# Reordering of the second block's input-projection matmuls, norm spreads and depthwise-conv taps on TensorE and VectorE

A Trainium2 kernel in raw Bass, reviewed for correctness before it was run.

## The reference

~~~python
import jax, jax.numpy as jnp
from jax import lax
import numpy as np
D_MODEL = 1024
BATCH = 1
SEQ = 512
DEPTH = 1
D_MIX = 1024
POOL_WINDOWS = (2, 4, 8, 16)
POOL_WIDTH = 512
POOL_GROUP = POOL_WIDTH // len(POOL_WINDOWS)
N_HEADS = 8
N_KV_HEADS = 2
HEAD_DIM = 64
ATTN_WIDTH = N_HEADS * HEAD_DIM
KV_WIDTH = N_KV_HEADS * HEAD_DIM
N_IDX_HEADS = 8
IDX_DIM = 64
TOPK_MAX = 256
ROPE_THETA = 10000.0
Q_BLOCK = 128
EPS = 1e-6
SPLITS = (POOL_WIDTH, POOL_WIDTH, ATTN_WIDTH, KV_WIDTH, KV_WIDTH, ATTN_WIDTH,
          N_IDX_HEADS * IDX_DIM, IDX_DIM, N_IDX_HEADS)
D_IN_PROJ = 2888
def rms_norm(x, w):
    xf = x.astype(jnp.float32)
    y = xf * lax.rsqrt(jnp.mean(xf * xf, axis=-1, keepdims=True) + EPS)
    return (y * w.astype(jnp.float32)).astype(x.dtype)
def rope(x, pos):
    d = x.shape[-1]
    half = d // 2
    freqs = ROPE_THETA ** (-jnp.arange(half, dtype=jnp.float32) / half)
    ang = pos.astype(jnp.float32)[:, None] * freqs[None, :]
    cos = jnp.cos(ang)[None, :, None, :]
    sin = jnp.sin(ang)[None, :, None, :]
    xf = x.astype(jnp.float32)
    x1, x2 = xf[..., :half], xf[..., half:]
    out = jnp.concatenate([x1 * cos - x2 * sin, x2 * cos + x1 * sin], axis=-1)
    return out.astype(x.dtype)
def pool_mixer(u, w_pool, pool_scale):
    B, S, _ = u.shape
    ug = u.reshape(B, S, len(POOL_WINDOWS), POOL_GROUP).astype(jnp.float32)
    cs = jnp.cumsum(ug, axis=1)
    n_avail = jnp.arange(1, S + 1)
    means = []
    for g, w in enumerate(POOL_WINDOWS):
        csg = cs[:, :, g]
        lag = jnp.pad(csg, ((0, 0), (w, 0), (0, 0)))[:, :S]
        cnt = jnp.minimum(n_avail, w).astype(jnp.float32)[None, :, None]
        means.append((csg - lag) / cnt)
    pooled = jnp.stack(means, axis=2) - ug
    mixed = jnp.einsum('bsgc,gcd->bsgd', pooled, w_pool.astype(jnp.float32))
    mixed = mixed.reshape(B, S, POOL_WIDTH) * pool_scale.astype(jnp.float32)
    return mixed.astype(u.dtype)
def dsa_attention(q, k, v, q_idx, k_idx, w_idx):
    B, S = q.shape[0], q.shape[1]
    nb = S // Q_BLOCK
    k_top = min(TOPK_MAX, S // 4)
    grp = N_HEADS // N_KV_HEADS
    key_pos = jnp.arange(S)
    kf_idx = k_idx.astype(jnp.float32)
    def to_blocks(a):
        return jnp.moveaxis(a.reshape(B, nb, Q_BLOCK, *a.shape[2:]), 1, 0)
    def one_block(args):
        blk, qb, qib, wb = args
        q_pos = blk * Q_BLOCK + jnp.arange(Q_BLOCK)
        logits = jnp.einsum('bqhd,bsd->bqhs', qib.astype(jnp.float32), kf_idx) * (IDX_DIM ** -0.5)
        score = jnp.einsum('bqhs,bqh->bqs', jax.nn.relu(logits),
                           wb.astype(jnp.float32)) * (N_IDX_HEADS ** -0.5)
        causal = key_pos[None, :] <= q_pos[:, None]
        score = jnp.where(causal[None], score, -jnp.inf)
        _, sel = lax.top_k(score, k_top)
        valid = sel <= q_pos[None, :, None]
        k_sel = jax.vmap(lambda kk, ii: kk[ii])(k, sel)
        v_sel = jax.vmap(lambda vv, ii: vv[ii])(v, sel)
        qg = qb.reshape(B, Q_BLOCK, N_KV_HEADS, grp, HEAD_DIM).astype(jnp.float32)
        s = jnp.einsum('bqhgd,bqkhd->bqhgk', qg, k_sel.astype(jnp.float32)) * (HEAD_DIM ** -0.5)
        s = jnp.where(valid[:, :, None, None, :], s, -jnp.inf)
        p = jax.nn.softmax(s, axis=-1)
        o = jnp.einsum('bqhgk,bqkhd->bqhgd', p, v_sel.astype(jnp.float32))
        return o.reshape(B, Q_BLOCK, ATTN_WIDTH).astype(q.dtype)
    out = lax.map(one_block, (jnp.arange(nb), to_blocks(q), to_blocks(q_idx), to_blocks(w_idx)))
    return jnp.moveaxis(out, 0, 1).reshape(B, S, ATTN_WIDTH)
def first_inputs(seed: int = 0) -> dict:
    key = jax.random.key(seed)
    ks = jax.random.split(key, 12)
    f32 = jnp.float32
    x = jax.random.normal(ks[0], (BATCH, SEQ, D_MODEL), f32)
    c = jax.random.normal(ks[1], (BATCH, D_MODEL), f32)
    norm_w = 1.0 + 0.1 * jax.random.normal(ks[2], (DEPTH, D_MODEL), f32)
    w_ada = jax.random.normal(ks[3], (DEPTH, D_MODEL, 3 * D_MODEL), f32) * D_MODEL ** -0.5
    b_ada = 0.01 * jax.random.normal(ks[4], (DEPTH, 3 * D_MODEL), f32)
    w_in = jax.random.normal(ks[5], (DEPTH, D_MODEL, D_IN_PROJ), f32) * D_MODEL ** -0.5
    q_norm_w = 1.0 + 0.1 * jax.random.normal(ks[6], (DEPTH, HEAD_DIM), f32)
    k_norm_w = 1.0 + 0.1 * jax.random.normal(ks[7], (DEPTH, HEAD_DIM), f32)
    w_pool = jax.random.normal(ks[8], (DEPTH, len(POOL_WINDOWS), POOL_GROUP, POOL_GROUP), f32) * POOL_GROUP ** -0.5
    pool_scale = 1.0 + 0.1 * jax.random.normal(ks[9], (DEPTH, POOL_WIDTH), f32)
    w_out = jax.random.normal(ks[10], (DEPTH, D_MIX, D_MODEL), f32) * D_MIX ** -0.5
    return {"x": x, "c": c, "norm_w": norm_w, "w_ada": w_ada, "b_ada": b_ada,
            "w_in": w_in, "q_norm_w": q_norm_w, "k_norm_w": k_norm_w,
            "w_pool": w_pool, "pool_scale": pool_scale, "w_out": w_out}
def first_block(x, c, norm_w, w_ada, b_ada, w_in, q_norm_w, k_norm_w, w_pool, pool_scale, w_out):
    B, S, _ = x.shape
    pos = jnp.arange(S)
    split_points = [int(p) for p in np.cumsum(SPLITS)[:-1]]
    for l in range(DEPTH):
        mod = jnp.einsum('bd,de->be', jax.nn.silu(c), w_ada[l]) + b_ada[l]
        shift, scale, gate = jnp.split(mod, 3, axis=-1)
        h = rms_norm(x, norm_w[l]) * (1.0 + scale[:, None, :]) + shift[:, None, :]
        proj = jnp.einsum('bsd,de->bse', h, w_in[l])
        u_pool, g_pool, q, k, v, g_attn, qi, ki, wi = jnp.split(proj, split_points, axis=-1)
        pool_out = pool_mixer(u_pool, w_pool[l], pool_scale[l]) * jax.nn.silu(g_pool)
        q = rope(rms_norm(q.reshape(B, S, N_HEADS, HEAD_DIM), q_norm_w[l]), pos)
        k = rope(rms_norm(k.reshape(B, S, N_KV_HEADS, HEAD_DIM), k_norm_w[l]), pos)
        v = v.reshape(B, S, N_KV_HEADS, HEAD_DIM)
        qi = rope(qi.reshape(B, S, N_IDX_HEADS, IDX_DIM), pos)
        ki = rope(ki[:, :, None, :], pos)[:, :, 0, :]
        attn_out = dsa_attention(q, k, v, qi, ki, wi) * jax.nn.silu(g_attn)
        y = jnp.einsum('bse,ed->bsd', jnp.concatenate([pool_out, attn_out], axis=-1), w_out[l])
        x = x + gate[:, None, :] * y
    return x
PLE_DIM = 256
MLA_HEADS = 8
QK_NOPE_DIM = 64
QK_ROPE_DIM = 32
V_HEAD_DIM = 64
Q_LORA_RANK = 384
KV_LORA_RANK = 256
CONV_CHANNELS = 512
CONV_WIDTH = 31
MLA_WIDTH = MLA_HEADS * V_HEAD_DIM
D_MIX_2 = MLA_WIDTH + CONV_CHANNELS
IN_PROJ_DIM = Q_LORA_RANK + KV_LORA_RANK + QK_ROPE_DIM + 2 * CONV_CHANNELS
D_FF = 2816
FFN_CONV_WIDTH = 3
NORM_EPS = 1e-6
def rms_norm_2(x, g):
    xf = x.astype(jnp.float32)
    y = xf * lax.rsqrt(jnp.mean(xf * xf, axis=-1, keepdims=True) + NORM_EPS)
    return (y * g.astype(jnp.float32)).astype(x.dtype)
def layer_norm(x, g, b):
    xf = x.astype(jnp.float32)
    mu = jnp.mean(xf, axis=-1, keepdims=True)
    xc = xf - mu
    y = xc * lax.rsqrt(jnp.mean(xc * xc, axis=-1, keepdims=True) + NORM_EPS)
    return (y * g.astype(jnp.float32) + b.astype(jnp.float32)).astype(x.dtype)
def causal_depthwise_conv(x, w, b):
    k = w.shape[0]
    out = lax.conv_general_dilated(
        x, w[:, None, :].astype(x.dtype), window_strides=(1,), padding=((k - 1, 0),),
        dimension_numbers=('NWC', 'WIO', 'NWC'), feature_group_count=x.shape[-1])
    return out + b.astype(x.dtype)
def apply_rope(x, cos, sin):
    x1, x2 = jnp.split(x, 2, axis=-1)
    return jnp.concatenate([x1 * cos - x2 * sin, x1 * sin + x2 * cos], axis=-1)
def causal_mla_attention(q_nope, q_rope, k_nope, k_rope, v):
    b, s, h, _ = q_nope.shape
    nb = s // Q_BLOCK
    scale = (QK_NOPE_DIM + QK_ROPE_DIM) ** -0.5
    k_idx = jnp.arange(s)
    def to_blocks(t):
        return jnp.moveaxis(t.reshape(b, nb, Q_BLOCK, *t.shape[2:]), 1, 0)
    def block(args):
        qn, qr, start = args
        sc = (jnp.einsum('bqhd,bkhd->bhqk', qn, k_nope, preferred_element_type=jnp.float32)
              + jnp.einsum('bqhr,bkr->bhqk', qr, k_rope, preferred_element_type=jnp.float32)) * scale
        q_idx = start + jnp.arange(Q_BLOCK)
        sc = jnp.where(k_idx[None, :] <= q_idx[:, None], sc, -jnp.inf)
        pr = jax.nn.softmax(sc, axis=-1).astype(v.dtype)
        return jnp.einsum('bhqk,bkhd->bqhd', pr, v)
    starts = jnp.arange(nb) * Q_BLOCK
    out = lax.map(block, (to_blocks(q_nope), to_blocks(q_rope), starts))
    return jnp.moveaxis(out, 0, 1).reshape(b, s, h * V_HEAD_DIM)
def hybrid_mixer(xn, cos, sin, w_in, g_q_a, w_q_b, g_kv_a, w_kv_b,
                 conv_w, conv_b, conv_ln_g, conv_ln_b, w_o):
    b, s, _ = xn.shape
    proj = xn @ w_in
    o1 = Q_LORA_RANK
    o2 = o1 + KV_LORA_RANK
    o3 = o2 + QK_ROPE_DIM
    q_a, kv_a, k_rope, conv_in = jnp.split(proj, [o1, o2, o3], axis=-1)
    q = (rms_norm_2(q_a, g_q_a) @ w_q_b).reshape(b, s, MLA_HEADS, QK_NOPE_DIM + QK_ROPE_DIM)
    q_nope, q_rope = jnp.split(q, [QK_NOPE_DIM], axis=-1)
    kv = (rms_norm_2(kv_a, g_kv_a) @ w_kv_b).reshape(b, s, MLA_HEADS, QK_NOPE_DIM + V_HEAD_DIM)
    k_nope, v = jnp.split(kv, [QK_NOPE_DIM], axis=-1)
    q_rope = apply_rope(q_rope, cos[:, :, None, :], sin[:, :, None, :])
    k_rope = apply_rope(k_rope, cos, sin)
    attn = causal_mla_attention(q_nope, q_rope, k_nope, k_rope, v)
    a, gate = jnp.split(conv_in, 2, axis=-1)
    c = a * jax.nn.sigmoid(gate)
    c = causal_depthwise_conv(c, conv_w, conv_b)
    c = jax.nn.silu(layer_norm(c, conv_ln_g, conv_ln_b))
    return jnp.concatenate([attn, c], axis=-1) @ w_o
def conv_gated_ffn(xn, w_gate, w_up, dw_w, dw_b, w_down):
    g = causal_depthwise_conv(xn @ w_gate, dw_w, dw_b)
    return (jax.nn.gelu(g, approximate=True) * (xn @ w_up)) @ w_down
def second_inputs(seed: int = 0) -> dict:
    key = jax.random.key(seed)
    ks = iter(jax.random.split(key, 40))
    def w(shape, fan_in):
        return jax.random.normal(next(ks), shape, jnp.float32) * fan_in ** -0.5
    def gain(shape):
        return 1.0 + 0.05 * jax.random.normal(next(ks), shape, jnp.float32)
    def bias(shape):
        return 0.01 * jax.random.normal(next(ks), shape, jnp.float32)
    L = DEPTH
    x = jax.random.normal(next(ks), (BATCH, SEQ, D_MODEL), jnp.float32)
    p = jax.random.normal(next(ks), (DEPTH, BATCH, SEQ, PLE_DIM), jnp.float32)
    positions = jnp.broadcast_to(jnp.arange(SEQ, dtype=jnp.int32)[None, :], (BATCH, SEQ))
    return {
        "x": x,
        "p": p,
        "positions": positions,
        "g_mix_pre": gain((L, D_MODEL)),
        "w_in": w((L, D_MODEL, IN_PROJ_DIM), D_MODEL),
        "g_q_a": gain((L, Q_LORA_RANK)),
        "w_q_b": w((L, Q_LORA_RANK, MLA_HEADS * (QK_NOPE_DIM + QK_ROPE_DIM)), Q_LORA_RANK),
        "g_kv_a": gain((L, KV_LORA_RANK)),
        "w_kv_b": w((L, KV_LORA_RANK, MLA_HEADS * (QK_NOPE_DIM + V_HEAD_DIM)), KV_LORA_RANK),
        "conv_w": w((L, CONV_WIDTH, CONV_CHANNELS), CONV_WIDTH),
        "conv_b": bias((L, CONV_CHANNELS)),
        "conv_ln_g": gain((L, CONV_CHANNELS)),
        "conv_ln_b": bias((L, CONV_CHANNELS)),
        "w_o": w((L, D_MIX_2, D_MODEL), D_MIX_2),
        "g_mix_post": gain((L, D_MODEL)),
        "g_ffn_pre": gain((L, D_MODEL)),
        "w_ffn_gate": w((L, D_MODEL, D_FF), D_MODEL),
        "w_ffn_up": w((L, D_MODEL, D_FF), D_MODEL),
        "ffn_dw_w": w((L, FFN_CONV_WIDTH, D_FF), FFN_CONV_WIDTH),
        "ffn_dw_b": bias((L, D_FF)),
        "w_ffn_down": w((L, D_FF, D_MODEL), D_FF),
        "g_ffn_post": gain((L, D_MODEL)),
        "w_ple_proj": w((L, PLE_DIM, D_MODEL), PLE_DIM),
        "g_ple": gain((L, D_MODEL)),
        "w_ple_gate": w((L, D_MODEL, D_MODEL), D_MODEL),
    }
def second_block(x, p, positions, g_mix_pre, w_in, g_q_a, w_q_b, g_kv_a, w_kv_b,
              conv_w, conv_b, conv_ln_g, conv_ln_b, w_o, g_mix_post, g_ffn_pre,
              w_ffn_gate, w_ffn_up, ffn_dw_w, ffn_dw_b, w_ffn_down, g_ffn_post,
              w_ple_proj, g_ple, w_ple_gate):
    inv_freq = ROPE_THETA ** (-jnp.arange(0, QK_ROPE_DIM, 2, dtype=jnp.float32) / QK_ROPE_DIM)
    ang = positions.astype(jnp.float32)[..., None] * inv_freq
    cos = jnp.cos(ang).astype(x.dtype)
    sin = jnp.sin(ang).astype(x.dtype)
    h = x
    for i in range(DEPTH):
        mix = hybrid_mixer(rms_norm_2(h, g_mix_pre[i]), cos, sin, w_in[i], g_q_a[i], w_q_b[i],
                           g_kv_a[i], w_kv_b[i], conv_w[i], conv_b[i], conv_ln_g[i],
                           conv_ln_b[i], w_o[i])
        h = h + rms_norm_2(mix, g_mix_post[i])
        ffn = conv_gated_ffn(rms_norm_2(h, g_ffn_pre[i]), w_ffn_gate[i], w_ffn_up[i],
                             ffn_dw_w[i], ffn_dw_b[i], w_ffn_down[i])
        h = h + rms_norm_2(ffn, g_ffn_post[i])
        e = rms_norm_2(p[i] @ w_ple_proj[i], g_ple[i])
        h = h + jax.nn.sigmoid(h @ w_ple_gate[i]) * e
    return h
def setup_inputs(seed=0):
    out = dict(first_inputs(seed))
    for name, value in second_inputs(seed + 1).items():
        if name != "x":
            out[name + "_2"] = value
    return out
def reference(
    x, c, norm_w, w_ada, b_ada, w_in, q_norm_w, k_norm_w, w_pool, pool_scale, w_out, p_2,
    positions_2, g_mix_pre_2, w_in_2, g_q_a_2, w_q_b_2, g_kv_a_2, w_kv_b_2, conv_w_2, conv_b_2,
    conv_ln_g_2, conv_ln_b_2, w_o_2, g_mix_post_2, g_ffn_pre_2, w_ffn_gate_2, w_ffn_up_2,
    ffn_dw_w_2, ffn_dw_b_2, w_ffn_down_2, g_ffn_post_2, w_ple_proj_2, g_ple_2, w_ple_gate_2,
):
    x = first_block(
        x, c, norm_w, w_ada, b_ada, w_in, q_norm_w, k_norm_w, w_pool, pool_scale, w_out,
    )
    return second_block(
        x, p_2, positions_2, g_mix_pre_2, w_in_2, g_q_a_2, w_q_b_2, g_kv_a_2, w_kv_b_2,
        conv_w_2, conv_b_2, conv_ln_g_2, conv_ln_b_2, w_o_2, g_mix_post_2, g_ffn_pre_2,
        w_ffn_gate_2, w_ffn_up_2, ffn_dw_w_2, ffn_dw_b_2, w_ffn_down_2, g_ffn_post_2,
        w_ple_proj_2, g_ple_2, w_ple_gate_2,
    )
_drawn_inputs = setup_inputs
def setup_inputs(seed=0):
    import zlib
    import numpy as np
    out = dict(_drawn_inputs(seed))
    spreads = {}
    factors = {'b_ada': 4.308,
     'q_norm_w': 6.878,
     'k_norm_w': 7.204,
     'g_q_a_2': 6.939,
     'g_kv_a_2': 3.761,
     'conv_b_2': 32.814,
     'conv_ln_b_2': 55.007,
     'ffn_dw_b_2': 8.0,
     'g_ple_2': 3.846,
     'conv_ln_g_2': 8.0,
     'g_ffn_post_2': 2.74}
    for name, (base, spread) in spreads.items():
        noise = np.random.default_rng([zlib.crc32(name.encode()), seed]).standard_normal(out[name].shape)
        drawn = base * np.exp(spread * noise) if base else spread * noise
        out[name] = __import__('jax').numpy.asarray(drawn.astype(out[name].dtype))
    for name, factor in factors.items():
        out[name] = (out[name] * factor).astype(out[name].dtype)
    return out
~~~

## The kernel before

This version passed the check below.

Parts that the change does not touch are left out, as marked.

~~~python
from contextlib import ExitStack
import concourse.bass as bass
import numpy as np
from concourse import mybir
ALU = mybir.AluOpType
ACT = mybir.ActivationFunctionType
F32 = mybir.dt.float32
F32R = mybir.dt.float32r
I32 = mybir.dt.int32
P = 128
T = 512
NT = T // P
D = 1024
KD = D // P
EPS = 1e-6
NEG = -1e30
TAKEN = -3e38
HD = 64
TOPK = min(256, T // 4)
FF = 2816
NJ = FF // P
CW = 31
CP = 32
SCALE1 = HD ** -0.5
SCALE2 = 96 ** -0.5
GATE, VALUE = (0, 1, 10, 11), (2, 3, 12, 13)
DVE_CONV = 3
RAWS = 3
HIS = 3
QORD = (3, 2, 0, 1)
SOFF = {3: 0, 2: 512, 0: 896, 1: 1024}
TOFF = {0: 0, 1: 512, 3: 896, 2: 1024}
QB = (("n", 0), ("n", 1), ("r", 0), ("n", 2), ("n", 3), ("r", 1))
INV2PI = float(np.float32(1 / (2 * np.pi)))
ROUND = 1.5 * 2 ** 23
_c1 = 6.28125
TWOPI = (_c1, float(np.uint32(np.float32(2 * np.pi - _c1).view(np.uint32) & 0xFFFFF000).view(np.float32)))
TWOPI = TWOPI + (float(np.float32(2 * np.pi - TWOPI[0] - TWOPI[1])),)
# ... lines 39 to 42 left out
VECS = [("c", 8), ("norm_w", 8), ("b_ada", 24), ("pool_scale", 4), ("g_mix_pre_2", 8), ("g_mix_post_2", 8),
# ... lines 44 to 46 left out
NV = sum(n for _, n in VECS)
# ... lines 48 to 105 left out
def build(nc, a, out):
    ctx = ExitStack()
    with ctx:
        def sb(name, shape, dt=F32):
            return ctx.enter_context(nc.sbuf_tensor(name, shape, dt))
        def sem(name):
            return ctx.enter_context(nc.semaphore(name))
# ... lines 113 to 122 left out
        R, _ = place("R", [P, KD, T])
# ... lines 124 to 129 left out
        M, _ = place("M", [P, 4 * T + 16])
# ... lines 131 to 136 left out
        ps = ctx.enter_context(nc.psum_tensor("ps", [P, 8, 512], F32))
# ... lines 138 to 220 left out
        W_FFN = len(wchunk) - NJ - 2 * KD - 5
        W_DOWN = W_FFN + NJ
# ... lines 223 to 247 left out
        s_half = sem("s_half")
        s_blk = sem("s_blk")
        s_ev = {"A": sem("s_evA"), "D": sem("s_evD")}
        s_aux = sem("s_aux")
# ... lines 252 to 290 left out
        def filled(eng, name, i):
            eng.wait_ge(s_blk, first[name] + i + 1)
            return ps[:, bank(name, i), :]
        def afilled(eng, name, i=0):
            eng.wait_ge(s_aux, afirst[name] + i + 1)
            return ps[:, abank(name, i), :]
        def used(eng, w):
            if W_DOWN <= w < W_DOWN + 2 * KD and (w - W_DOWN) % 2 == 0:
                eng.wait_ge(s_half, (w - W_DOWN) // 2 + 1)
            else:
                eng.wait_ge(s_blk, chunk_end[w])
        def idx_item(n):
            return n % 12 // 4 + 1, 4 * (n // 12) + n % 4
# ... lines 304 to 341 left out
        def _(g):
# ... lines 343 to 411 left out
            for k in range(1, KD):
                g.tensor_tensor(mix[:, k, :], mix[:, k, :], rB, ALU.mult).then_inc(s_scaled, 1)
            g.wait_ge(s_blk, first["down"])
            g.dma_start(pTf, a["pT"].rearrange("k p t -> p k t")).then_inc(s_p, 16)
            g.dma_start(grow, a["g_ple_2"][0].partition_broadcast(P)).then_inc(s_grow, 16)
# ... lines 417 to 691 left out
        def _(pe):
            mm = nc.tensor.matmul
            an, bn = [0], [0]
            def begin(name, i):
                b = first[name] + i
                assert b == bn[0], (name, i, b, bn[0])
# ... lines 698 to 710 left out
            def exact(dst, wh, wl, xh, xl, start, stop):
                mm(dst, wh, xh, start=start, stop=False)
                mm(dst, wh, xl, start=False, stop=False)
                return mm(dst, wl, xh, start=False, stop=stop)
            def weights(w, sel):
                ci = wchunk[w]
                k, n = chunks[ci][2:]
# ... lines 718 to 720 left out
                return [(sel(h[:, i, :]), sel(lo[:, i, :])) for i in range(k)]
            def cols_of(c0, c1):
                return lambda v: v[:, c0:c1]
            def product(dst, wts, movers, k0=0, k1=None, start=True, stop=True):
                k1 = len(wts) if k1 is None else k1
                for k in range(k0, k1):
# ... lines 727 to 766 left out
            def chunk(names, movers=h1, step=P):
                for n, (name, i) in enumerate(names):
                    product(begin(name, i), weights(w[0], cols_of(n * step, (n + 1) * step)), movers) \
                        .then_inc(s_blk, 1)
                w[0] += 1
            group = [(begin("kiw", 0)[0:72, :], weights(0, cols_of(0, 72)))]
            product(*group[0], h1, 0, 4, stop=False)
            for i in range(2):
                group.append((begin("qi", i), weights(1, cols_of(P * i, P * i + P))))
                product(*group[1 + i], h1, 0, 4, stop=False)
            for k in range(4, KD):
                for dst, wts in group:
                    ins = product(dst, wts, h1, k, k + 1, start=False, stop=(k == KD - 1))
                    if k == KD - 1:
                        ins.then_inc(s_blk, 1)
            w[0] = 2
            took(pe, "kiw", 0)
# ... lines 784 to 796 left out
            def woven(names, n):
                for b, (name, i) in enumerate(names):
                    dst, wts = begin(name, i), weights(w[0], cols_of(b * P, (b + 1) * P))
                    for k in range(KD):
                        ins = product(dst, wts, h1, k, k + 1, start=(k == 0), stop=(k == KD - 1))
                        if k == KD - 1:
                            ins.then_inc(s_blk, 1)
                        if k < 6:
                            qt, h = idx_item(n)
# ... lines 806 to 821 left out
                             con[:, C_HS:C_HS + 2], start=(i == 0 and t == 0), stop=True, skip_group_check=True)
                return ins
            pe.wait_ge(s_v, 1)
            head_sums(0, sqk, ("k", 0)).then_inc(s_cs, 1)
            for i in range(3):
                head_sums(1 + i, gat[:, i, :], ("q", i)).then_inc(s_cs, 1)
            chunk([("ga", 0), ("ga", 1)])
            head_sums(4, gat[:, 3, :], ("q", 3)).then_inc(s_cs, 1)
            pe.wait_ge(s_ga, 4)
            dst = abegin("gmod")
            for c in range(8):
                ins = mm(dst[:, c:c + 1], gacc[:, c * P:(c + 1) * P], ones, start=True, stop=True)
            ins.then_inc(s_aux, 1)
            turn("krot", 0, rot64, kraw, ("k", 0))
            turn("qrot", 0, rot64, qT[:, 0, :], ("q", 0))
            chunk([("ga", 2), ("ga", 3)])
            for i in range(1, 4):
                turn("qrot", i, rot64, qT[:, i, :], ("q", i))
            pe.wait_ge(s_rs, 2)
            dst = abegin("kb")
            for t in range(NT):
                ins = nc.tensor.transpose(dst[:, t * P:(t + 1) * P], kbx[:, t, :], ident)
            ins.then_inc(s_aux, 1)
            dst = abegin("vtok")
            took(pe, "vT", 0)
            for t in range(NT):
                ins = nc.tensor.transpose(dst[:, t * P:(t + 1) * P], vT[:, t * P:(t + 1) * P], ident)
            ins.then_inc(s_aux, 1)
            chunk([("u", 0), ("u", 1)])
            chunk([("u", 2), ("u", 3)])
            chunk([("gp", 0), ("gp", 1)])
            pe.wait_ge(s_wp, 16)
            def pool(i):
                pe.wait_ge(s_pld, i + 1)
                mm(abegin("pool", i), wpt[:, i, :], uT[:, i, :], start=True, stop=True).then_inc(s_aux, 1)
            pool(0)
            chunk([("gp", 2), ("gp", 3)])
            for i in range(1, 4):
                pool(i)
            def attention(base, scores, values, p, pT, pair_free):
                def qk(h):
                    for n, qt in enumerate(QORD):
                        b = (4, 5, 5, 6)[n]
                        if h and n != 2:
                            pe.wait_ge(s_msk, base * 32 + 4 * (h - 1) + (1, 3, 3, 4)[n])
                        o = SOFF[qt] % 512
                        scores(h, qt, ps[:, b, o:o + (qt + 1) * P]).then_inc(s_qk, 1)
                def turn_p(h):
                    pe.wait_ge(s_pn, base * 32 + 4 * h + 4)
                    for b, kts in enumerate(((0,), (1, 3), (2,))):
                        if h:
                            pe.wait_ge(s_pc, base * 24 + 3 * (h - 1) + b + 1)
                        for kt in kts:
                            for qt in range(kt, NT):
                                o = TOFF[kt] % 512 + P * (qt - kt)
                                s = SOFF[qt] + P * kt
                                ins = nc.tensor.transpose(ps[:, b, o:o + P], p[h % 3][:, s:s + P], ident)
                        ins.then_inc(s_pt, 1)
                def pv(h):
                    if h % 2 == 0 and h >= 4:
                        pe.wait_ge(*pair_free(h // 2 - 2))
                    pe.wait_ge(s_pc, base * 24 + 3 * h + 3)
                    for kt in range(NT):
                        ins = mm(ps[HD * (h % 2):HD * (h % 2) + HD, obank(h // 2), P * kt:T], values(h, kt),
                                 pT[h % 2][:, TOFF[kt]:TOFF[kt] + T - P * kt], start=(kt == 0), stop=(kt == NT - 1),
                                 skip_group_check=True)
                    ins.then_inc(s_pv, 1)
                qk(0)
                qk(1)
                for h in range(8):
                    if h < 6:
                        qk(h + 2)
                    if h:
                        pv(h - 1)
                    turn_p(h)
                pv(7)
            def scores1(h, qt, dst):
                b0, n = HD * (h % 2), (qt + 1) * P
                pe.wait_ge(s_ql, 2 + h + 1)
                mm(dst, Bh[:, h, qt * P:n], Bl[:, h // 4, 0:n], start=True, stop=False)
                return mm(dst, Bh[b0:b0 + HD, h, qt * P:n], Bl[b0:b0 + HD, 2 + h // 4, 0:n], start=False, stop=True)
            for i in range(4):
                took(pe, "gp", i)
            for i in range(2, 4):
                atook(pe, "pool", i)
            attention(0, scores1, lambda h, kt: vtok[:, kt * P + HD * (h // 4):kt * P + HD * (h // 4) + HD], p1, pT1,
                      lambda pair: (s_ao, pair + 1))
            mixer1 = ([(pmh[:, k, :], pml[:, k, :], (s_ml, k + 1)) for k in range(4)]
                      + [(aoh[:, k, :], aol[:, k, :], (s_ml, k + 5)) for k in range(4)])
            for i in range(0, 8, 2):
                chunk([("y", i), ("y", i + 1)], mixer1)
                if i:
                    for j in (i - 2, i - 1):
                        sum_sq(sqy[j % 2], j, KD, (s_v, 2) if j == 0 else None)
            hg = [(Bh[:, k, :], Bl[:, k, :], (s_hl, 8 + k + 1)) for k in range(KD)]
            product(begin("in2", 0), weights(w[0], cols_of(0, P)), hg).then_inc(s_blk, 1)
            for j in (6, 7):
                sum_sq(sqy[j % 2], j, KD)
            product(begin("in2", 1), weights(w[0], cols_of(P, 2 * P)), hg).then_inc(s_blk, 1)
            w[0] += 1
            pe.wait_ge(s_rs, 3)
            spread("n2", kcol(2))
            for i in range(2, 8, 2):
                chunk([("in2", i), ("in2", i + 1)], hg)
            for i in range(2):
                sum_sq(sq2[i % 2], i, 3, (s_v, 3))
            product(begin("in2", 8), weights(w[0], cols_of(0, P)), hg).then_inc(s_blk, 1)
            sum_sq(sq2[0], 2, 3)
            product(begin("in2", 9), weights(w[0], cols_of(32, 160)), hg).then_inc(s_blk, 1)
            w[0] += 1
            sum_sq(sq2[1], 0, 2, (s_v, 4))
            sum_sq(sq2[0], 1, 2)
            product(begin("in2", 10), weights(w[0], cols_of(0, P)), hg).then_inc(s_blk, 1)
            turn("krrot", 0, rot32, kro, ("in2", 9))
            pe.wait_ge(s_rs, 4)
            spread("n3", kcol(3))
            pe.wait_ge(s_rs, 5)
            spread("n4", kcol(4))
            product(begin("in2", 11), weights(w[0], cols_of(P, 2 * P)), hg).then_inc(s_blk, 1)
            w[0] += 1
            chunk([("in2", 12), ("in2", 13)], hg)
            qn = [(qnh[:, k, :], qnl[:, k, :], (s_hl, 16 + k + 1)) for k in range(3)]
            kvn = [(kvh[:, k, :], kvl[:, k, :], (s_hl, 19 + k + 1)) for k in range(2)]
            for c in range(2):
                chunk([("qb", 3 * c + n) for n in range(3)], qn)
            for i in range(4):
                product(begin("kn", i), weights(w[0], cols_of(P * i, P * i + P)), kvn).then_inc(s_blk, 1)
            for i in range(2):
                turn("q2rot", i, rot32, qro[:, i, :], ("qb", 3 * i + 2))
            for t in range(NT):
                wts = weights(w[0], cols_of(512, 1024))
                dst = begin("v2", t)
                for k in range(2):
                    sl = slice(t * P, (t + 1) * P)
                    (wh, wl), (xh, xl, _) = wts[k], kvn[k]
                    mm(dst, xh[:, sl], wh, start=(k == 0), stop=False)
                    mm(dst, xh[:, sl], wl, start=False, stop=False)
                    ins = mm(dst, xl[:, sl], wh, start=False, stop=(k == 1))
                ins.then_inc(s_blk, 1)
            w[0] += 1
            def scores2(h, qt, dst):
                b0, r0 = HD * (h % 2), 32 * (h % 4)
                q0, n = qt * P, (qt + 1) * P
                mm(dst, qno[b0:b0 + HD, h // 2, q0:q0 + P], kno[b0:b0 + HD, h // 2, 0:n], start=True, stop=False)
                return mm(dst, qro[r0:r0 + 32, h // 4, q0:q0 + P], kro[r0:r0 + 32, 0:n], start=False, stop=True,
                          tile_position=(r0, 0))
            for i in range(4):
                took(pe, "v2", i)
            atook(pe, "q2rot", 1)
            pe.wait_ge(s_kr4, 3)
            pe.wait_ge(s_q2, 2)
            attention(1, scores2, lambda h, kt: v2[:, kt, HD * h:HD * h + HD], p2, pT2,
                      lambda pair: (s_ml, 8 + pair + 1))
            mixer2 = [(Bh[:, k, :], Bl[:, k, :], (s_ml, 8 + k + 1)) for k in range(KD)]
            pe.wait_ge(s_ml, 11)
            halves = []
            for i in range(4):
                halves.append((begin("mix", i), weights(w[0] + i // 2, cols_of(P * (i % 2), P * (i % 2) + P))))
                if i == 1:
                    pe.wait_ge(s_v, 5)
                    for j in range(4):
                        if j < DVE_CONV:
                            pe.wait_ge(s_cv, j + 1)
                        else:
                            pe.wait_ge(s_cvp, j - DVE_CONV + 1)
                        ins = sums(cacc[:, j, :], j, 4)
                    ins.then_inc(s_mus, 1)
                if i < 3:
                    product(*halves[i], mixer2, 0, 4, stop=False)
                if i == 1:
                    pe.wait_ge(s_mu, 1)
                    spread("lnm", mu)
            for j in range(4):
                sum_sq(v2[:, j, :], j, 4)
            product(*halves[3], mixer2, 0, 2, stop=False)
            pe.wait_ge(s_rs, 6)
            spread("lnv", kcol(5))
            product(*halves[3], mixer2, 2, 4, start=False, stop=False)
            for i in range(4):
                product(*halves[i], mixer2, 4, 8, start=False).then_inc(s_blk, 1)
                if i >= 2:
                    sum_sq(sq2[i % 2], i - 2, KD, (s_v, 6), via=("mix", i - 2))
            w[0] += 2
            for i in range(4, 8, 2):
                chunk([("mix", i), ("mix", i + 1)], mixer2)
                for j in (i - 2, i - 1):
                    sum_sq(sq2[j % 2], j, KD, via=("mix", j))
            for j in (6, 7):
                sum_sq(sq2[j % 2], j, KD, via=("mix", j))
            pe.wait_ge(s_rs, 7)
            spread("n6", kcol(6))
            h2 = [(Bh[:, k, :], Bl[:, k, :], (s_hl, 21 + k + 1)) for k in range(KD)]
            pair = [(begin("ffn", i), weights(w[0], cols_of(P * i, P * i + P))) for i in range(2)]
            for k in range(KD):
                for i in range(2):
                    ins = product(*pair[i], h2, k, k + 1, start=(k == 0), stop=(k == KD - 1))
                    if k == KD - 1:
                        ins.then_inc(s_blk, 1)
            for k in range(KD):
                sum_sq(mix[:, k, :], k, KD, (s_v, 7))
            w[0] += 1
            product(begin("ffn", 2), weights(w[0], cols_of(0, P)), h2).then_inc(s_blk, 1)
            pe.wait_ge(s_rs, 8)
            spread("n7", kcol(7))
            product(begin("ffn", 3), weights(w[0], cols_of(P, 2 * P)), h2).then_inc(s_blk, 1)
            w[0] += 1
            for j in range(2, NJ):
                chunk([("ffn", 2 * j), ("ffn", 2 * j + 1)], h2)
            ff = [(fh[:, k, :], fl[:, k, :], (s_fl, k + 1)) for k in range(NJ)]
            for e in range(KD):
                dst = begin("down", e)
                product(dst, weights(w[0], cols_of(0, P)), ff[0:11], stop=False).then_inc(s_half, 1)
                product(dst, weights(w[0] + 1, cols_of(0, P)), ff[11:22], start=False).then_inc(s_blk, 1)
                w[0] += 2
                if e:
                    sum_sq(cv[(e - 1) % 2], e - 1, KD, (s_v, 8), via=("down", e - 1))
            sum_sq(cv[1], 7, KD, via=("down", 7))
            pe.wait_ge(s_pTl, 2)
            for i in range(8):
                t, hf = i // 2, i % 2
                wts = weights(w[0], cols_of(512 * hf, 512 * hf + 512))
                dst = begin("e", i)
                for k in range(2):
                    sl = slice(t * P, (t + 1) * P)
                    wh, wl = wts[k]
                    mm(dst, pTh[:, k, sl], wh, start=(k == 0), stop=False)
                    mm(dst, pTh[:, k, sl], wl, start=False, stop=False)
                    ins = mm(dst, pTl[:, k, sl], wh, start=False, stop=(k == 1))
                ins.then_inc(s_blk, 1)
                if i == 1:
                    pe.wait_ge(s_rs, 9)
# ... lines 1053 to 1060 left out
            for c in range(4):
                wts = weights(w[0], cols_of(0, 256))
                if c == 0:
                    dsts = [begin(*gate_block(t))[:, 0:256] for t in range(NT)]
                    for k in range(KD):
                        pe.wait_ge(s_hl, 29 + k + 1)
                        for t in range(NT):
                            ins = gate(dsts[t], t, k)
                            if k == KD - 1:
                                ins.then_inc(s_blk, 1)
                else:
                    for t in range(NT):
                        dst = begin(*gate_block(4 * c + t))[:, 0:256]
                        for k in range(KD):
                            ins = gate(dst, t, k)
                        ins.then_inc(s_blk, 1)
                w[0] += 1
                if c < 2:
                    for i in range(4 * c, 4 * c + 4):
                        t, hf = i % 4, i // 4
                        dst = begin(("h3a", "h3b")[hf], t)
                        for k in range(4):
                            ins = nc.tensor.transpose(dst[:, k * P:(k + 1) * P], R[:, 4 * hf + k, t * P:(t + 1) * P],
                                                      ident)
                        ins.then_inc(s_blk, 1)
            assert w[0] == len(wchunk) and an[0] == len(aplan) and bn[0] == len(plan)
        @block.vector
        def _(dve):
# ... lines 1089 to 1284 left out
            def pooled(g):
                wdw = 2 << g
                S = pp[g % 2][:, CP:CP + T]
# ... lines 1288 to 1332 left out
                    link(v.reciprocal(rsm[:, h % 2, :], sm[:, h % 2, :]))
                    for qt in QORD:
                        o, wd = SOFF[qt], (qt + 1) * P
                        s = p[h % 3][:, o:o + wd]
                        v.tensor_scalar(s, s, rsm[:, h % 2, qt:qt + 1], None, ALU.mult).then_inc(s_pn, 1)
                masked(0)
                for h in range(8):
                    if h < 7:
                        masked(h + 1)
                    paired = take_pair and h >= 3 and h % 2
                    if paired:
                        take_pair(h // 2 - 1)
                    normalised(h)
                    between(h)
                    if paired:
                        out_pair(h // 2 - 1)
                if take_pair:
                    take_pair(3)
                    out_pair(3)
            def negate1(h):
                return v.scalar_tensor_tensor(nb[:, h % 2, :], mx[:, h % 2, :], -1.0, rqs[:, :, h], ALU.mult, ALU.mult)
            def low_q(h):
                b0 = HD * (h % 2)
                dve.wait_ge(s_qh, 2 + h + 1)
                v.tensor_tensor(Bh[HD - b0:2 * HD - b0, h, :], qT[b0:b0 + HD, h // 2, :],
                                Bh[b0:b0 + HD, h, :].bitcast(F32), ALU.subtract).then_inc(s_ql, 1)
            for h in range(3):
                low_q(h)
            def between1(h):
                if h < 5:
                    low_q(h + 3)
                if h < 4:
                    dve.wait_ge(s_mh, h + 1)
                    v.tensor_tensor(pml[:, h, :], uT[:, h, :], pmh[:, h, :].bitcast(F32),
                                    ALU.subtract).then_inc(s_ml, 1)
                lo(h == 2)
            def take1(pair):
                dve.wait_ge(s_pv, 2 * pair + 2)
                if pair:
                    dve.wait_ge(s_ml, 4 + pair)
                v.tensor_tensor(ao, ps[:, obank(pair), :], gat[:, pair, :], ALU.mult).then_inc(s_ao, 1)
            def out1(pair):
                dve.wait_ge(s_mh, 4 + pair + 1)
                v.tensor_tensor(aol[:, pair, :], ao, aoh[:, pair, :].bitcast(F32), ALU.subtract).then_inc(s_ml, 1)
            attention(0, lambda qt: tri if qt == 0 else sc[:, qt, 0:(qt + 1) * P], negate1, p1, take1, out1, between1)
            for k in range(KD):
                v.scalar_tensor_tensor(R[:, k, :], filled(dve, "y", k), gtcol[:, k:k + 1], R[:, k, :], ALU.mult,
                                       ALU.add).then_inc(evD, 1)
                took(dve, "y", k)
                dve.wait_ge(s_hh, 8 + k + 1)
                v.scalar_tensor_tensor(Bl[:, k, :], R[:, k, :], col("g_mix_pre_2", k), Bh[:, k, :].bitcast(F32),
                                       ALU.mult, ALU.subtract).then_inc(s_hl, 1)
                if k % 2:
                    lo(1)
            norm(21, D, 2)
            atook(dve, "n2")
            def tmul(dst, i, signal):
                v.tensor_tensor(dst, filled(dve, "in2", i), rB, ALU.mult).then_inc(signal, 1)
            cs, tap_at = [0], [0] * 4
            taps = [(j, t) for t in range(10) for j in range(2)]
            taps += [(j, t + (10 if j < 2 else 0)) for t in range(CW) for j in range(DVE_CONV) if j == 2 or t + 10 < CW]
            def conv(n):
                for _ in range(min(n, len(taps) - cs[0])):
                    j, t = taps[cs[0]]
                    src = cpad[:, j, CP - (CW - 1) + t:CP - (CW - 1) + t + T]
                    wcol = col("conv_w_2", t * 4 + j)
                    if t == 0:
                        ins = v.tensor_scalar(cacc[:, j, :], src, wcol, col("conv_b_2", j), ALU.mult, ALU.add)
                    else:
                        dve.wait_ge(dch, tap_at[j])
                        ins = v.scalar_tensor_tensor(cacc[:, j, :], src, wcol, cacc[:, j, :], ALU.mult, ALU.add)
                    if t < CW - 1:
                        ins.then_inc(dch, 1)
                        dc[0] += 1
                        tap_at[j] = dc[0]
                    else:
                        ins.then_inc(s_cv, 1)
                    cs[0] += 1
            dve.wait_ge(s_cpz, 1)
            def gates(j0):
                for j in (j0, j0 + 1):
                    tmul(gt2[:, j % 2, :], GATE[j], evD)
            def gated(j0):
                for j in (j0, j0 + 1):
                    tmul(tmpa, VALUE[j], evD)
                    took(dve, "in2", VALUE[j])
                    dve.wait_ge(s_sg, j + 1)
                    ins = v.tensor_tensor(cpad[:, j, CP:CP + T], tmpa, gt2[:, j % 2, :], ALU.mult)
                    if j < DVE_CONV:
                        link(ins)
                    else:
                        ins.then_inc(s_cp, 1)
                        dve.wait_ge(s_cp, j - DVE_CONV + 1)
            gates(0)
            lo(1)
            gated(0)
            lo(1)
            conv(6)
            for i in range(2):
                tmul(qa[:, i, :], 4 + i, evD)
            lo(1)
            conv(8)
            tmul(qa[:, 2, :], 6, evD)
            tmul(kva[:, 0, :], 7, evD)
            lo(1)
            conv(6)
            tmul(kva[:, 1, :], 8, evD)
            tmul(kro, 9, evD)
            took(dve, "in2", 9)
            norm(24, 384, 3)
            norm(26, 256, 4)
            gates(2)
            lo(1)
            dve.wait_ge(s_tab, 2)
            rope(kro, kro, "krrot", 0, tmp=(s2c, tmpa)).then_inc(s_kr, 1)
            b = afilled(dve, "n3")
            for i in range(3):
                v.scalar_tensor_tensor(qa[:, i, :], qa[:, i, :], col("g_q_a_2", i), b, ALU.mult, ALU.mult) \
                    .then_inc(s_qn if i < 2 else aevD, 1)
            b = afilled(dve, "n4")
            for i in range(2):
                v.scalar_tensor_tensor(kva[:, i, :], kva[:, i, :], col("g_kv_a_2", i), b, ALU.mult, ALU.mult) \
                    .then_inc(s_qn if i < 1 else aevD, 1)
            for i in range(3):
                dve.wait_ge(s_hh, 16 + i + 1)
                v.tensor_tensor(qnl[:, i, :], qa[:, i, :], qnh[:, i, :].bitcast(F32), ALU.subtract).then_inc(s_hl, 1)
            for i in range(2):
                dve.wait_ge(s_hh, 19 + i + 1)
                v.tensor_tensor(kvl[:, i, :], kva[:, i, :], kvh[:, i, :].bitcast(F32), ALU.subtract).then_inc(s_hl, 1)
            lo(1)
            gated(2)
            lo(1)
            conv(2)
            lo(1)
            conv(6)
            for i in range(2):
                took(dve, "qb", 3 * i + 2)
                rope(qro[:, i, :], qro[:, i, :], "q2rot", i, tmp=(s2c, tmpa)).then_inc(s_q2, 1)
                if i == 0:
                    lo(1)
                dve.wait_ge(s_q2, i + 1)
            conv(3)
            def negate2(h):
                return v.tensor_scalar(nb[:, h % 2, :], mx[:, h % 2, :], -SCALE2, None, ALU.mult)
            def out2(pair):
                dve.wait_ge(s_mh, 8 + pair + 1)
                v.tensor_tensor(Bl[:, pair, :], ps[:, obank(pair), :], Bh[:, pair, :].bitcast(F32),
                                ALU.subtract).then_inc(s_ml, 1)
            def between2(h):
                if h >= 3 and h % 2:
                    out2(h // 2 - 1)
                conv(7)
                if h == 3:
                    lo(1)
            attention(1, lambda qt: con[:, C_TRI + 384 - P * qt:C_TRI + 512], negate2, p2, None, None, between2)
            out2(3)
            conv(len(taps))
            dve.wait_ge(s_mus, 1)
            v.tensor_scalar(mu, ps[:, 4, 0:NT], 1.0 / 512, None, ALU.mult).then_inc(s_mu, 1)
            b = afilled(dve, "lnm")
            for j in range(4):
                v.tensor_tensor(cacc[:, j, :], cacc[:, j, :], b, ALU.subtract).then_inc(s_ln if j < 3 else aevD, 1)
            norm(30, 512, 5)
            b = afilled(dve, "lnv")
            for j in range(4):
                v.tensor_tensor(cacc[:, j, :], cacc[:, j, :], b, ALU.mult).then_inc(s_ln2 if j < 3 else aevD, 1)
            for j in range(4):
                dve.wait_ge(s_mh, 12 + j + 1)
                v.tensor_tensor(Bl[:, 4 + j, :], cacc[:, j, :], Bh[:, 4 + j, :].bitcast(F32),
                                ALU.subtract).then_inc(s_ml, 1)
            lo(3)
            norm(38, D, 6)
            def low2(k):
                dve.wait_ge(s_hh, 21 + k + 1)
                v.scalar_tensor_tensor(Bl[:, k, :], R[:, k, :], col("g_ffn_pre_2", k), Bh[:, k, :].bitcast(F32),
                                       ALU.mult, ALU.subtract).then_inc(s_hl, 1)
            atook(dve, "n6")
            link(v.tensor_tensor(mix[:, 0, :], mix[:, 0, :], rB, ALU.mult))
            for k in range(KD):
                if k:
                    dve.wait_ge(s_scaled, k)
                v.tensor_tensor(R[:, k, :], R[:, k, :], mix[:, k, :], ALU.add).then_inc(s_h2, 1)
                dve.wait_ge(s_h2, k + 1)
                if k:
                    low2(k - 1)
            low2(KD - 1)
            lo(1)
            norm(46, D, 7)
            atook(dve, "n7")
            link(v.memset(zg[:, 0:16], 0.0))
            for j in range(NJ):
                c = cv[j % 2]
                if j:
                    dve.wait_ge(s_z, j)
                if j > 1:
                    dve.wait_ge(s_fl, j - 1)
                v.tensor_tensor(zg[:, 16:16 + T], filled(dve, "ffn", 2 * j), rBf, ALU.mult).then_inc(evD, 1)
                took(dve, "ffn", 2 * j)
                link(v.tensor_scalar(c, zg[:, 16:16 + T], col("ffn_dw_w_2", 2 * NJ + j), col("ffn_dw_b_2", j),
                                     ALU.mult, ALU.add))
                link(v.scalar_tensor_tensor(c, zg[:, 15:15 + T], col("ffn_dw_w_2", NJ + j), c, ALU.mult, ALU.add))
                v.scalar_tensor_tensor(c, zg[:, 14:14 + T], col("ffn_dw_w_2", j), c, ALU.mult,
                                       ALU.add).then_inc(s_z, 1)
                if j:
                    dve.wait_ge(s_fd, j)
                v.tensor_tensor(up, filled(dve, "ffn", 2 * j + 1), rBf, ALU.mult).then_inc(evD, 1)
                dve.wait_ge(s_gl, j + 1)
                took(dve, "ffn", 2 * j + 1)
                v.tensor_tensor(c, c, up, ALU.mult).then_inc(s_fd, 1)
                lo(1)
                dve.wait_ge(s_fh, j + 1)
                v.tensor_tensor(fl[:, j, :], c, fh[:, j, :].bitcast(F32), ALU.subtract).then_inc(s_fl, 1)
            for e in range(KD):
                lo(1)
                if e == 0:
                    for k in range(2):
                        dve.wait_ge(s_pTh, k + 1)
                        v.tensor_tensor(pTl[:, k, :], pTf[:, k, :], pTh[:, k, :].bitcast(F32),
                                        ALU.subtract).then_inc(s_pTl, 1)
                if e < KD - 1:
                    lo(1)
            norm(54, D, 8)
            def square_e(i):
                t, hf = i // 2, i % 2
                took(dve, "e", i)
                src = etok[:, t, 512 * hf:512 * hf + 512]
                link(v.tensor_tensor_reduce(out=cosT, in0=src, in1=src, scale=1.0, scalar=0.0, op0=ALU.mult,
                                            op1=ALU.add, accum_out=sse[:, t, hf:hf + 1]))
            for i in range(3):
                square_e(i)
            def low3(k):
                dve.wait_ge(s_hh, 29 + k + 1)
                v.tensor_tensor(h3l[:, k, :], R[:, k, :], h3h[:, k, :].bitcast(F32), ALU.subtract).then_inc(s_hl, 1)
            for k in range(KD):
                dve.wait_ge(s_scaled, KD + k)
                v.tensor_tensor(R[:, k, :], R[:, k, :], fo[:, k, :], ALU.add).then_inc(s_h3, 1)
                dve.wait_ge(s_h3, k + 1)
                if k:
                    low3(k - 1)
            low3(KD - 1)
            lo(1)
            def token_major(hf):
                for t in range(NT):
                    v.tensor_copy(htok[:, t, 512 * hf:512 * hf + 512],
                                  filled(dve, ("h3a", "h3b")[hf], t)).then_inc(evD, 1)
# ... lines 1578 to 1601 left out
def kernel(**inputs):
# ... lines 1603 to 1627 left out
    args = {name: nc.dram_tensor(f"in_{name}_dram", v.shape, _mybir.dt.from_np(v.dtype), kind="ExternalInput").ap()
            for name, v in arrays.items()}
    out = nc.dram_tensor("out_0_dram", (1, T, D), _mybir.dt.float32, kind="ExternalOutput").ap()
# ... lines 1631 to 1634 left out
~~~

## The change

The change fills idle time around the two latent RMS norms of the second block. TensorE issues "in2" blocks 10 and 11 earlier, so it has matmuls to run while it would otherwise wait for the kv squares and for the norm factors. VectorE brings four convolution taps forward, between `norm(24, 384, 3)` and `norm(26, 256, 4)`, and takes four away from the later `conv(6)`. The total number of taps issued before the second attention stays the same.

~~~diff
--- before.py
+++ after.py
@@ -928,18 +928,18 @@
             product(begin("in2", 8), weights(w[0], cols_of(0, P)), hg).then_inc(s_blk, 1)
             sum_sq(sq2[0], 2, 3)
             product(begin("in2", 9), weights(w[0], cols_of(32, 160)), hg).then_inc(s_blk, 1)
             w[0] += 1
+            product(begin("in2", 10), weights(w[0], cols_of(0, P)), hg).then_inc(s_blk, 1)
             sum_sq(sq2[1], 0, 2, (s_v, 4))
             sum_sq(sq2[0], 1, 2)
-            product(begin("in2", 10), weights(w[0], cols_of(0, P)), hg).then_inc(s_blk, 1)
             turn("krrot", 0, rot32, kro, ("in2", 9))
+            product(begin("in2", 11), weights(w[0], cols_of(P, 2 * P)), hg).then_inc(s_blk, 1)
+            w[0] += 1
             pe.wait_ge(s_rs, 4)
             spread("n3", kcol(3))
             pe.wait_ge(s_rs, 5)
             spread("n4", kcol(4))
-            product(begin("in2", 11), weights(w[0], cols_of(P, 2 * P)), hg).then_inc(s_blk, 1)
-            w[0] += 1
             chunk([("in2", 12), ("in2", 13)], hg)
             qn = [(qnh[:, k, :], qnl[:, k, :], (s_hl, 16 + k + 1)) for k in range(3)]
             kvn = [(kvh[:, k, :], kvl[:, k, :], (s_hl, 19 + k + 1)) for k in range(2)]
             for c in range(2):
@@ -1439,8 +1439,9 @@
             tmul(kva[:, 1, :], 8, evD)
             tmul(kro, 9, evD)
             took(dve, "in2", 9)
             norm(24, 384, 3)
+            conv(4)
             norm(26, 256, 4)
             gates(2)
             lo(1)
             dve.wait_ge(s_tab, 2)
@@ -1463,9 +1464,9 @@
             gated(2)
             lo(1)
             conv(2)
             lo(1)
-            conv(6)
+            conv(2)
             for i in range(2):
                 took(dve, "qb", 3 * i + 2)
                 rope(qro[:, i, :], qro[:, i, :], "q2rot", i, tmp=(s2c, tmpa)).then_inc(s_q2, 1)
                 if i == 0:
~~~

## The check

The check is the build for the chip, then a run in the instruction-level simulator with its race detector on. The run must end, and the outputs must be finite and agree with the reference within bounds. The ways it can end:

A. it passes
B. a data race: two accesses to the same memory (SBUF, PSUM or DRAM) that nothing orders, a PSUM bank conflict among them
C. a semaphore race: a wait that different increments can meet, or an increment or clear that is not ordered with a wait and can change what the wait sees
D. deadlock or hang: instructions wait on each other for ever, whether the build finds the cycle, the simulator stops, or the run times out
E. NaN or inf turns up in an output or on the way
F. wrong values: finite, but they differ from the reference by more than the check allows
G. a read of memory that was never written or still holds another tile's data, or an access out of bounds
H. the build refuses the kernel: no space, an operand or instruction that the hardware rules do not allow, or a check of the builder such as low-precision accumulation
I. the chip stops the program with an error

## The review, before the run

**Convolution taps on VectorE (highest risk).** `conv(n)` consumes the fixed list `taps` through `cs[0]`. It does not check that the channel group it reads has been produced.

- The first part, `[(j, t) for t in range(10) for j in range(2)]`, has 20 entries and touches only groups 0 and 1.
- The second part runs, per `t`, over `j in range(DVE_CONV)` with `DVE_CONV = 3`. It starts (0,10), (1,10), (2,0), (0,11), (1,11), (2,1).

The taps issued before `norm(24, 384, 3)` are `conv(6)`, `conv(8)` and `conv(6)`, which is 20. The old code therefore used up the two-group prefix exactly. It issued nothing more until after `gated(2)`.

The new `conv(4)` issues entries 20 to 23: (0,10), (1,10), **(2,0)**, (0,11). Tap (2,0) runs `v.tensor_scalar(cacc[:, 2, :], src, wcol, col("conv_b_2", 2), ...)`. Its `src` is `cpad[:, 2, 2:514]`, since CP - (CW-1) = 2.

Columns 2 to 31 are left padding, presumably the zeros behind `dve.wait_ge(s_cpz, 1)`. Columns 32 to 513 are data. The only shown writer of that data is `v.tensor_tensor(cpad[:, j, CP:CP + T], tmpa, gt2[:, j % 2, :], ALU.mult)` at j = 2. That sits in `gated(2)`, well after both norms, `gates(2)`, the key rope and the low halves. VectorE runs in program order, so the tap reads group 2 before it exists.

The tap is not repeated, because `cs[0]` moves on. Later group-2 taps start at (2,1) in the `conv(2)` after `gated(2)` and add onto the bad `cacc[:, 2, :]`. For 128 of 512 channels and tokens 30 to 511, the lag-30 product uses whatever those bytes held.

**What that looks like.** `place` and the address plan are not shown. By size, `fh` and `fl` are 44 KiB per partition each, next to R, Bh, Bl and the weight buffers. SBUF is therefore tight, and `cpad` very likely shares space with first-block tensors. Stale data is then finite and the run reaches the comparison.

Even if the bytes were zero, one of 31 similar-sized taps is lost in a quarter of the conv channels, roughly 18% of their RMS. LayerNorm, the eightfold `conv_ln_g` and `w_o` carry that forward, far above the error of a hi/lo-split kernel. Never-written bytes would instead end in G, as a read of memory that was never written. Old masked scores of order -1e30 could overflow the squares. An earlier tenant not yet ordered with VectorE would be a race.

**TensorE order.** Main blocks still run 9, 10, 11, 12, so the `begin` assertion and the `s_blk` counts hold. Auxiliary order (q sums, kv sums, krrot, n3, n4) is unchanged. Blocks 4 to 9 are all evacuated on VectorE before `norm(24)`. A bank predecessor among them cannot block 10 or 11.

**Cycle through weights.** Block 10 now precedes the kv sums that `norm(26)` needs. Its low halves must already be issued before `norm(24)`, because `gates(2)` always needed blocks 10 and 11 and no `lo` call lies between. No cycle found.

**Statistics bank.** The kv sums keep their `(s_v, 4)` gate, and both norms keep their order. The moved matmuls do not touch that path.

**Semaphores.** New taps increment `dch` and `dc` together, and `tap_at[j]` records the right value. The tap count before attention is 31 in both versions (20+2+6+3 against 20+4+2+2+3). `s_cv` still fires at t = 30 for each group.

**WAR.** The later write of `cpad[:, 2]` follows the early read on the same engine, with linked `dch` waits between. `cacc[:, 2, :]` is also first written earlier than before. An overlay there is a smaller doubt.

**Shapes and dtypes.** These are unchanged.

The place deserving least trust is `conv(4)` between the two norms.

A 3%, B 6%, C 1%, D 3%, E 10%, F 66%, G 10%, H 0.5%, I 0.5%

Forecast: F

## The result

The version gave wrong values.

~~~text
output 0 (1, 512, 1024): relative error 5.852e-02 (under 2e-2 is asked for); farthest at (0, 139, 798): -12.44765853881836 for -10.380733489990234
~~~

## The repair

A later version passed the same check. Against the failing version:

~~~diff
--- before.py
+++ after.py
@@ -972,37 +972,38 @@
             pe.wait_ge(s_q2, 2)
             attention(1, scores2, lambda h, kt: v2[:, kt, HD * h:HD * h + HD], p2, pT2,
                       lambda pair: (s_ml, 8 + pair + 1))
             mixer2 = [(Bh[:, k, :], Bl[:, k, :], (s_ml, 8 + k + 1)) for k in range(KD)]
             pe.wait_ge(s_ml, 11)
             halves = []
             for i in range(4):
                 halves.append((begin("mix", i), weights(w[0] + i // 2, cols_of(P * (i % 2), P * (i % 2) + P))))
                 if i == 1:
+                    product(*halves[1], mixer2, 0, 2, stop=False)
                     pe.wait_ge(s_v, 5)
                     for j in range(4):
                         if j < DVE_CONV:
                             pe.wait_ge(s_cv, j + 1)
                         else:
                             pe.wait_ge(s_cvp, j - DVE_CONV + 1)
                         ins = sums(cacc[:, j, :], j, 4)
                     ins.then_inc(s_mus, 1)
-                if i < 3:
-                    product(*halves[i], mixer2, 0, 4, stop=False)
-                if i == 1:
+                    product(*halves[1], mixer2, 2, 4, start=False, stop=False)
                     pe.wait_ge(s_mu, 1)
                     spread("lnm", mu)
+                elif i < 3:
+                    product(*halves[i], mixer2, 0, 4, stop=False)
             for j in range(4):
                 sum_sq(v2[:, j, :], j, 4)
-            product(*halves[3], mixer2, 0, 2, stop=False)
+            product(*halves[3], mixer2, 0, 1, stop=False)
             pe.wait_ge(s_rs, 6)
             spread("lnv", kcol(5))
-            product(*halves[3], mixer2, 2, 4, start=False, stop=False)
+            product(*halves[3], mixer2, 1, 4, start=False, stop=False)
             for i in range(4):
                 product(*halves[i], mixer2, 4, 8, start=False).then_inc(s_blk, 1)
                 if i >= 2:
                     sum_sq(sq2[i % 2], i - 2, KD, (s_v, 6), via=("mix", i - 2))
             w[0] += 2
             for i in range(4, 8, 2):
                 chunk([("mix", i), ("mix", i + 1)], mixer2)
                 for j in (i - 2, i - 1):
                     sum_sq(sq2[j % 2], j, KD, via=("mix", j))
@@ -1429,19 +1430,19 @@
             lo(1)
             conv(6)
             for i in range(2):
                 tmul(qa[:, i, :], 4 + i, evD)
             lo(1)
             conv(8)
             tmul(qa[:, 2, :], 6, evD)
             tmul(kva[:, 0, :], 7, evD)
             lo(1)
-            conv(6)
+            conv(2)
             tmul(kva[:, 1, :], 8, evD)
             tmul(kro, 9, evD)
             took(dve, "in2", 9)
             norm(24, 384, 3)
             conv(4)
             norm(26, 256, 4)
             gates(2)
             lo(1)
             dve.wait_ge(s_tab, 2)
@@ -1459,19 +1460,19 @@
                 v.tensor_tensor(qnl[:, i, :], qa[:, i, :], qnh[:, i, :].bitcast(F32), ALU.subtract).then_inc(s_hl, 1)
             for i in range(2):
                 dve.wait_ge(s_hh, 19 + i + 1)
                 v.tensor_tensor(kvl[:, i, :], kva[:, i, :], kvh[:, i, :].bitcast(F32), ALU.subtract).then_inc(s_hl, 1)
             lo(1)
             gated(2)
             lo(1)
             conv(2)
             lo(1)
-            conv(2)
+            conv(6)
             for i in range(2):
                 took(dve, "qb", 3 * i + 2)
                 rope(qro[:, i, :], qro[:, i, :], "q2rot", i, tmp=(s2c, tmpa)).then_inc(s_q2, 1)
                 if i == 0:
                     lo(1)
                 dve.wait_ge(s_q2, i + 1)
             conv(3)
             def negate2(h):
                 return v.tensor_scalar(nb[:, h % 2, :], mx[:, h % 2, :], -SCALE2, None, ALU.mult)
~~~

## Which parts matter

Each of these was run through the same check:

- only the part of the repair at lines 1438 to 1438 (from `conv(6)`) of the failing version: passed the check
- only the part of the repair at lines 1468 to 1468 (from `conv(2)`) of the failing version: gave wrong values, as before

## Why

The cause is the new `conv(4)` between `norm(24, 384, 3)` and `norm(26, 256, 4)`, given how many taps have been taken before it.

`conv(n)` takes the next n entries of `taps` through `cs[0]`. It never asks whether the channel group it reads has been filled. The first part of the list, `[(j, t) for t in range(10) for j in range(2)]`, has 20 entries and touches groups 0 and 1 only. After it come (0,10), (1,10), (2,0), (0,11), counted from `for t in range(CW) for j in range(DVE_CONV)` with `DVE_CONV = 3`.

Before the norms VectorE issues `conv(6)`, `conv(8)` and `conv(6)`, which is exactly 20. In the version before the change the next call, `conv(2)`, stood after `gated(2)`. In the failing version `conv(4)` takes entries 20 to 23 while `gated(2)` is still ahead in VectorE's program. The third of these is (2,0).

Tap (2,0) is the `t == 0` branch, `v.tensor_scalar(cacc[:, j, :], src, wcol, col("conv_b_2", j), ALU.mult, ALU.add)`, and it waits on nothing. Its `src` begins at column CP - (CW - 1) = 2. The data of group 2 starts at column `CP` = 32 and is written by `v.tensor_tensor(cpad[:, j, CP:CP + T], tmpa, gt2[:, j % 2, :], ALU.mult)` inside `gated(2)`. So from token 30 onward the tap multiplies old bytes.

The cursor has moved on, so the tap is never redone. Later group 2 taps add onto that accumulator. The lag-30 term is wrong in 128 of the 512 convolution channels. LayerNorm, the gain and `w_o` carry it to the output. The reported farthest element is at token 139, past token 30; the relative error reported for the output is 5.852e-02 against 2e-2.

The part of the repair at line 1438, `conv(6)` to `conv(2)`, removes the fault, and alone it passed. Then 6+8+2+4 = 20 taps precede `gated(2)`, all from the two-group prefix. Tap (2,0) now follows the write of its source. This is a cure: the read again comes after its producer on the same engine, and the added `conv(4)` stays in place.

The part at line 1468, `conv(2)` to `conv(6)`, gave wrong values on its own. In the full repair it only restores four taps before the second attention, for a total of 31. Without it 27 are issued there, and `conv(7)` and `conv(len(taps))` finish the list.

The edits around `halves`, `spread("lnm", mu)` and `spread("lnv", kcol(5))` on TensorE have nothing to do with the fault, since the run that passed did without them. That run also kept the change's earlier "in2" blocks 10 and 11, so that reordering is harmless to this check.

What the old bytes held is not settled. They were evidently finite, but they may have been zeros or an earlier tenant's data. The placement of `cpad` and the extent of the clear behind `s_cpz` are not shown.

## On a chip

Yes, the result would be wrong on a chip too: the order of the VectorE program itself puts the read before the write, and the tensor-engine page of the Trainium skill gives VectorE a strict FIFO queue. The tap would use whatever the bytes of group 2 held and finish with a wrong result; nothing in the code shown would raise an error. The size of the error on a chip is not shown.

## The review in hindsight

The review was right in both cause and letter. The deciding step was to expand the tap list and count into it: "The taps issued before `norm(24, 384, 3)` are `conv(6)`, `conv(8)` and `conv(6)`, which is 20." That placed the new `conv(4)` on entries 20 to 23 and exposed (2,0) ahead of `gated(2)`. It also noticed that the cursor moves on, so the tap could not be repaired later.

The choice of F over E or G rested on weaker ground. "SBUF is therefore tight, and `cpad` very likely shares space with first-block tensors" is an inference about a placement that is left out. The result shows finite values but does not confirm shared space; bytes cleared beforehand would fit as well. The review covered that case with its estimate for a lost tap, so the forecast did not hang on the guess.

Its finding that the TensorE reorder was safe is borne out by the run that repaired only line 1438.

## What to carry to other kernels

Where work is drawn from an ordered list by a shared cursor, moving a call earlier can change which items the calls between its new place and its old one take. Count the items consumed up to each call, and check that each item's inputs have producers already issued and a wait that orders the read after them, on the same engine too. An unchanged total proves nothing about order: here 31 taps preceded attention in both versions, and the count ahead of `gated(2)` made the difference. Look hardest at first-touch items, such as the `t == 0` tap, which wait on no semaphore.
